# A change to a kernel

A Trainium2 kernel in raw Bass. Each change is traced through the code before it is run; then its result is given, and at the end why.

## The inputs

From the reference program:

~~~python
D_MODEL = 1024
BATCH = 1
SEQ = 256
DEPTH = 1
N_BRANCH = 3
SSM_GROUP_WIDTH = 16
SSM_GROUPS = 16
D_SSM = SSM_GROUP_WIDTH * SSM_GROUPS
SSM_STATE = 64
SSM_DT_MIN = 1e-3
SSM_DT_MAX = 1e-1
HGRN_HEADS = 4
HGRN_KDIM = 64
HGRN_VDIM = 64
D_HGRN_K = HGRN_HEADS * HGRN_KDIM
D_HGRN_V = HGRN_HEADS * HGRN_VDIM
HGRN_CHUNK = 64
MOBA_HEADS = 4
MOBA_HEAD_DIM = 64
D_MOBA = MOBA_HEADS * MOBA_HEAD_DIM
MOBA_BLOCK = 256
MOBA_TOPK = 3
MOBA_QUERY_BLOCK = 32
IN_WIDTHS = (D_SSM, D_HGRN_K, D_HGRN_K, D_HGRN_V, D_HGRN_V, D_MOBA, D_MOBA, D_MOBA, N_BRANCH * D_MODEL)
D_IN = sum(IN_WIDTHS)
N_EXPERTS = 64
TOP_K = 6
D_EXPERT = 256
D_SHARED = 256
ROUTED_SCALE = 2.5
MOE_ROW_BLOCK = 256
N_MOD = 6
EPS = 1e-6
kernel_name = 'hybrid_s5_hgrn2_moba_moe_adaln'
~~~

The reference program's inputs, by name, type and shape:

~~~text
x: float32 [1, 256, 1024]
c: float32 [1, 1024]
ada_w: float32 [1, 1024, 6144]
ada_b: float32 [1, 6144]
norm1_g: float32 [1, 1024]
w_in: float32 [1, 1024, 5120]
ssm_log_dt: float32 [1, 16]
ssm_lambda_re: float32 [1, 16, 64]
ssm_lambda_im: float32 [1, 16, 64]
ssm_b_re: float32 [1, 16, 64, 16]
ssm_b_im: float32 [1, 16, 64, 16]
ssm_c_re: float32 [1, 16, 16, 64]
ssm_c_im: float32 [1, 16, 16, 64]
ssm_d: float32 [1, 256]
ssm_w_glu: float32 [1, 256, 2048]
hgrn_lb_logits: float32 [1, 256]
hgrn_norm_g: float32 [1, 64]
hgrn_w_o: float32 [1, 256, 1024]
moba_q_norm_g: float32 [1, 64]
moba_k_norm_g: float32 [1, 64]
moba_w_o: float32 [1, 256, 1024]
w_out: float32 [1, 1024, 1024]
norm2_g: float32 [1, 1024]
router_w: float32 [1, 1024, 64]
router_bias: float32 [1, 64]
exp_w_gate: float32 [1, 64, 1024, 256]
exp_w_up: float32 [1, 64, 1024, 256]
exp_w_down: float32 [1, 64, 256, 1024]
shared_w_gate: float32 [1, 1024, 256]
shared_w_up: float32 [1, 1024, 256]
shared_w_down: float32 [1, 256, 1024]
~~~

## The kernel

This version passes the check below. Parts that the changes do not touch are left out, as marked.

~~~python
import math
from contextlib import ExitStack
import concourse.bass as bass
from concourse import mybir
F32 = mybir.dt.float32
BF16 = mybir.dt.bfloat16
I32 = mybir.dt.int32
U8 = mybir.dt.uint8
U32 = mybir.dt.uint32
ALU = mybir.AluOpType
ACT = mybir.ActivationFunctionType
AX = mybir.AxisListType
D = 1024
T = 256
PT = 128
TT = T // PT
KC = D // 128
HEADS = 4
# ... lines 19 to 26 left out
WCOLS = 6144
BLK = WCOLS // KC
# ... lines 29 to 36 left out
R_C, R_N1, R_N2, R_ADAB = 0, 8, 16, 24
# ... lines 38 to 62 stand in the diff
AT["sy"] = (ROTATE, 0)
def build(nc, a, out):
    ctx = ExitStack()
    with ctx:
        def sb(name, shape, dt=F32):
            return ctx.enter_context(nc.sbuf_tensor(name, shape, dt))
        def sem(name):
            return ctx.enter_context(nc.semaphore(name))
        ring = [sb(f"ring{n}", [128, WCOLS]) for n in range(WSLOTS)]
        ident = sb("ident", [128, 128])
        ones = sb("ones", [128, 128])
        before = sb("before", [128, 128])
# ... lines 75 to 77 left out
        iota_e = sb("iota_e", [128, E])
        rows = sb("rows", [128, 128])
# ... lines 80 to 89 stand in the diff
        sc = sb("sc", [128, 24, NSTATE_TILES])
        r3 = sb("r3", [128, 1536])
# ... lines 92 to 99 left out
        xs = sb("xs", [128, TT, D])
        hT = sb("hT", [128, KC, T])
# ... lines 102 to 105 left out
        gates = r1[:, :].rearrange("p (g t) -> p g t", g=24)
        row_i, col_i, xor_i = [act[:, 128 * n:128 * (n + 1)].bitcast(I32) for n in range(3)]
        def two(n):
# ... lines 109 to 114 stand in the diff
        s5tmp = r2[:, 4096:6656].rearrange("p (n t) -> p n t", n=5)
# ... lines 116 to 120 left out
        x1 = r2[:, 4096:6144].rearrange("p (m t) -> p m t", m=2)
        prob = act[:, 4096:4864].rearrange("p (h s) -> p h s", h=2)
        probT = r3[:, :].rearrange("p (h s) -> p h s", h=HEADS)
        qn, kn, mo = [xs[:, 0, 512 * n:512 * n + 512].rearrange("p (m t) -> p m t", m=2) if n < 2
# ... lines 125 to 131 stand in the diff
        h2T = r1[:, 3072:5120].rearrange("p (c t) -> p c t", c=8)
        hidS = hT[:, 0:2, :]
        silS = hT[:, 2:4, :]
        xe = hT[:, 4:8, :].rearrange("p c t -> p (c t)").rearrange("p (c s) -> p c s", c=8)
# ... lines 136 to 152 left out
        ps = [ctx.enter_context(nc.psum_tensor(f"bank{n}", [128, 512], F32)) for n in range(8)]
        w_full = [sem(f"w_full{n}") for n in range(WSLOTS)]
        w_free = sem("w_free")
        gu_full = [sem(f"gu_full{n}") for n in range(WSLOTS)]
        dn_full = [sem(f"dn_full{n}") for n in range(WSLOTS)]
        bank_full = [sem(f"bank_full{n}") for n in range(8)]
        bank_free = [sem(f"bank_free{n}") for n in range(8)]
        consts = sem("consts")
        small_in = sem("small_in")
        rows_ready = sem("rows_ready")
        x_in = sem("x_in")
        s5_in = sem("s5_in")
        bcast_in = sem("bcast_in")
# ... lines 166 to 171 stand in the diff
        bct_ready = sem("bct_ready")
        hT_ready, u_ready, f_exp, f_ready, logf_ready = (sem(n) for n in
                                                         ("hT_ready", "u_ready", "f_exp", "f_ready", "logf_ready"))
        vals_ready, qknorm_ready, qkT_ready = sem("vals_ready"), sem("qknorm_ready"), sem("qkT_ready")
        s5_state, s5_y, s5_tanh, s5_ready = sem("s5_state"), sem("s5_y"), sem("s5_tanh"), sem("s5_ready")
# ... lines 177 to 181 left out
        gate_ready, zs_ready, merged_ready = sem("gate_ready"), sem("zs_ready"), sem("merged_ready")
        mod_ready, diag_ready, row_ready = sem("mod_ready"), sem("diag_ready"), sem("row_ready")
        x1_ready, x1_sq, h2_ready, part_ready, h2T_ready = (sem(n) for n in
                                                            ("x1_ready", "x1_sq", "h2_ready", "part_ready", "h2T_ready"))
# ... lines 186 to 189 left out
        sel_ready, g_done, xe_full, swt_done, swt_full = (sem(n) for n in
                                                          ("sel_ready", "g_done", "xe_full", "swt_done", "swt_full"))
# ... lines 192 to 197 left out
        for s, blk in enumerate(BLOCKS):
            seen[s % WSLOTS] += 16 * n_dma.get(blk[0], 1)
            landed[blk] = (s % WSLOTS, seen[s % WSLOTS])
        def wait_full(eng, name):
            b, n = AT[name]
            eng.wait_ge(bank_full[b], n + 1)
            return ps[b]
        def free_of(name):
            return bank_free[AT[name][0]]
        @block.sync
        def _(sp):
            def w_view(w, lo, n):
                return w[:, lo:lo + n].rearrange("(c p) n -> p c n", p=128)
            def used(blk):
                if blk == ("shared", 0):
                    sp.wait_ge(acc_init, 1)
                elif blk in LAST_GROUP:
# ... lines 215 to 231 stand in the diff
                    sp.dma_start(dst[:, 0:4096].rearrange("p (c n) -> p c n", c=2),
                                 w_view(a["ssm_w_glu"][0], 0, 2 * D)).then_inc(w_full[slot], 16)
# ... lines 234 to 282 left out
        def _(pool):
            n = [0]
            def link(ins):
                n[0] += 1
                ins.then_inc(pool_seq, 1)
                pool.wait_ge(pool_seq, n[0])
# ... lines 289 to 302 left out
                               pattern=[[1, 128]], channel_multiplier=-1).then_inc(consts, 1)
# ... lines 304 to 323 stand in the diff
            e = nc.scalar
            n = [0]
            def link(ins):
                n[0] += 1
                ins.then_inc(act_seq, 1)
                act_e.wait_ge(act_seq, n[0])
            def vec(name):
                v = a[name][0]
# ... lines 332 to 341 stand in the diff
            small(R_D, 2, row(a["ssm_d"][0]))
            small(R_LB, 2, row(a["hgrn_lb_logits"][0]))
            for r, nm in ((R_QG, "moba_q_norm_g"), (R_KG, "moba_k_norm_g")):
                for k in range(2):
                    e.dma_start(rows[r:r + 1, 64 * k:64 * k + 64], a[nm][0:1, :]).then_inc(small_in, 16)
# ... lines 347 to 359 left out
            for tt in range(TT):
                if tt:
                    act_e.wait_ge(rowsq, tt)
                e.activation(tmp[:, :], xs[:, tt, :], ACT.Square, accum_out=st[:, tt:tt + 1]).then_inc(rowsq, 1)
            act_e.wait_ge(rowsq, 2)
# ... lines 365 to 377 stand in the diff
            b = wait_full(act_e, "pu")
            e.activation(flat(uT), b[:, :], ACT.Copy).then_inc(free_of("pu"), 1)
            b = wait_full(act_e, "pq")
            e.activation(flat(qT), b[:, :], ACT.Copy).then_inc(free_of("pq"), 1)
# ... lines 382 to 395 left out
            act_e.wait_ge(free_of("mq"), AT["mq"][1] + 1)
            act_e.wait_ge(vals_ready, 4)
            act_e.wait_ge(rowsq, 2)
            e.activation(tmp[:, 0:512], flat(mq), ACT.Square).then_inc(qk_sq, 1)
# ... lines 400 to 409 stand in the diff
                    lo, nn = (0, 128) if tt == 0 else (128, 256)
                    e.activation(prob[:, h % 2, lo:lo + nn], prob[:, h % 2, lo:lo + nn], ACT.Exp,
                                 bias=st[:, 8 + 2 * h + tt:9 + 2 * h + tt],
                                 accum_out=st[:, 16 + 2 * h + tt:17 + 2 * h + tt]).then_inc(sm_exp, 1)
# ... lines 414 to 446 stand in the diff
            act_e.wait_ge(qk_sq, 5)
# ... lines 448 to 453 stand in the diff
                b = wait_full(act_e, f"za{j}")
                if j >= 2:
# ... lines 456 to 467 stand in the diff
                    act_e.wait_ge(x1_sq, tt)
# ... lines 469 to 492 stand in the diff
            n_rounds = act_e.value_load(rounds_i[0:1, 0:1], min_val=1, max_val=MAX_ROUNDS)
# ... lines 494 to 503 left out
        def _(dve):
            v = nc.vector
            n = [0]
            def link(ins):
                n[0] += 1
                ins.then_inc(dve_seq, 1)
                dve.wait_ge(dve_seq, n[0])
            def mul(o, x, y):
                link(v.tensor_tensor(o, x, y, ALU.mult))
# ... lines 513 to 515 left out
                link(v.tensor_tensor(o, x, y, ALU.subtract))
# ... lines 517 to 522 stand in the diff
            b = wait_full(dve, "vt")
# ... lines 524 to 533 stand in the diff
                link(v.tensor_scalar(level_mask[:, k, :], xor_i[:, :], float(lv), None, ALU.is_ge))
# ... lines 535 to 574 left out
            for r, (x, y, op) in enumerate(((cr, ci, ALU.subtract), (ci, cr, ALU.add))):
# ... lines 576 to 578 left out
                for half_ in range(2):
                    pr = slice(64 * half_, 64 * half_ + 64)
                    link(v.tensor_tensor(bb[pr, r, :, 16 * half_:16 * half_ + 16], prod[pr], other[pr], op))
            for r in range(2):
                for half_ in range(2):
                    ins = v.tensor_scalar(pools[:, 1, r, :, 64 * half_:64 * half_ + 64], csrc[:, r, :, :],
# ... lines 585 to 590 stand in the diff
            link(v.memset(cosT[:, :, 0:1], 1.0))
            link(v.memset(sinT[:, :, 0:1], 0.0))
            w = 1
            while w < T:
# ... lines 595 to 604 left out
                mul(t3, es, es)
                mul(es, ec, es)
# ... lines 607 to 626 stand in the diff
            sub(st[:, 42:44], st[:, 42:44], st[:, 42:44])
            ts(st[:, 44:46], st[:, 42:44], -1.0, ALU.mult, 1.0, ALU.add)
            dve.wait_ge(free_of("pf"), AT["pf"][1] + 1)
# ... lines 630 to 745 left out
                              b[:, 0:256].rearrange("p (n t) -> p n t", n=2)).then_inc(free_of(f"L128{g}"), 1)
# ... lines 747 to 759 stand in the diff
            dve.wait_ge(o_sq, 3)
            link(v.reciprocal(r8, r8))
            b = wait_full(dve, "ho")
# ... lines 763 to 769 left out
            km = flat(keepm)
# ... lines 771 to 777 stand in the diff
            for j in range(KC):
                if j:
                    dve.wait_ge(merged_ready, j)
# ... lines 781 to 794 left out
            for tt in range(TT):
                for h in range(2):
# ... lines 797 to 799 left out
                    v.tensor_tensor(tmp2, b[:, :], g1row[:, cs_], ALU.mult).then_inc(free_of(f"wo{tt}{h}"), 1)
                    dve.wait_ge(free_of(f"wo{tt}{h}"), AT[f"wo{tt}{h}"][1] + 1)
                    v.tensor_tensor(x1[:, tt, cs_], x1[:, tt, cs_], tmp2, ALU.add).then_inc(x1_ready, 1)
                    dve.wait_ge(x1_ready, 2 * tt + h + 1)
# ... lines 804 to 819 stand in the diff
            flat_e = lambda z: z.rearrange("p m e -> p (m e)")
            ts(flat_e(s_r), flat_e(s_r), 1.0, ALU.add)
            v.reciprocal(flat_e(s_r), flat_e(s_r)).then_inc(free_of("rt"), 1)
# ... lines 823 to 846 left out
            v.tensor_reduce(st[:, 38:39], b[:, 128:192], AX.X, ALU.max).then_inc(free_of("ps"), 1)
# ... lines 848 to 905 left out
        def _(pe):
            def begin(name):
                b, cnt = AT[name]
                if cnt:
                    pe.wait_ge(bank_free[b], cnt)
                return ps[b]
            def end(name, ins):
                ins.then_inc(bank_full[AT[name][0]], 1)
            def block_of(blk):
                slot, cnt = landed[blk]
                pe.wait_ge(w_full[slot], cnt)
                return ring[slot]
            def view(w, width):
                return w[:, 0:KC * width].rearrange("p (c n) -> p c n", c=KC)
            pe.wait_ge(consts, 1)
            pe.wait_ge(small_in, 16 * 14)
            pe.wait_ge(rows_ready, 1)
# ... lines 923 to 944 stand in the diff
                    for tt in range(TT):
# ... lines 946 to 951 stand in the diff
                for m in range(4):
                    ins = pe.transpose(b[:, 128 * m:128 * m + 128], pools[:, r, m // 2, m % 2, :], ident[:, :])
# ... lines 954 to 957 left out
            def cols_of(b, lo, w, j):
                for c in range(KC):
                    ins = pe.matmul(b[:, lo:lo + 256], w[:, c, 128 * j:128 * j + 128], hT[:, c, :],
                                    start=(c == 0), stop=(c == KC - 1))
                return ins
# ... lines 963 to 982 left out
            w = view(block_of(("in", 2)), 512)
            for tt in range(TT):
# ... lines 985 to 997 stand in the diff
                    pe.wait_ge(free_of("bT"), AT["bT"][1] + 1)
                    pe.wait_ge(free_of("pu"), AT["pu"][1] + 1)
# ... lines 1000 to 1005 left out
            def s5_out(i):
                q, r = divmod(i, 4)
                pe.wait_ge(s5_state, 2 * i + 1)
                b = ps[AT["sy"][0]]
                for m in range(2):
                    ins = pe.matmul(b[32 * r:32 * r + 32, 256 * q:256 * q + 256], ct[:, 2 * m + q, 32 * r:32 * r + 32],
                                    s5tmp[:, 4, 256 * m:256 * m + 256], start=(m == 0), stop=(m == 1))
                if i < 7:
                    ins.then_inc(s5_state, 1)
                else:
                    end("sy", ins)
            def turn_qk(src, g):
                pe.wait_ge(qknorm_ready, 2)
                b = begin(g)
                for c in range(2):
                    for tt in range(TT):
                        ins = pe.transpose(b[:, 256 * c + 128 * tt:256 * c + 128 * tt + 128],
                                           src[:, tt, 128 * c:128 * c + 128], ident[:, :])
                end(g, ins)
# ... lines 1025 to 1052 left out
            def level(k):
                lv = 0 if k == 0 else LEVELS[k - 1]
                q_, k_ = (qT, key) if k == 0 else (qe, ke)
                if k == 0:
                    pe.wait_ge(f_ready, 1)
                    pe.wait_ge(free_of("pq"), AT["pq"][1] + 1)
                else:
                    pe.wait_ge(lv_ready, 2 * k)
                for odd, g in enumerate("ab"):
                    b = begin(f"L{lv}{g}")
                    pr = slice(64 * odd, 64 * odd + 64)
                    pairs = [(c, tt, tt) for c in range(2) for tt in range(TT)] if lv < 128 else [(0, 0, 1), (1, 0, 1)]
                    for m, (c, ks, qs) in enumerate(pairs):
                        ins = pe.matmul(b[:, 128 * m:128 * m + 128], k_[pr, c, 128 * ks:128 * ks + 128],
                                        q_[pr, c, 128 * qs:128 * qs + 128], start=True, stop=True)
                    end(f"L{lv}{g}", ins)
            for i in range(8):
                bu(i)
                if i == 1:
# ... lines 1072 to 1107 stand in the diff
            b = begin("ho")
            for h in range(HEADS):
# ... lines 1110 to 1112 left out
                pe.matmul(o0, score_h[:, n0, :], hi[:, 0, hd], start=True, stop=True)
# ... lines 1114 to 1119 stand in the diff
                for tt in range(TT):
# ... lines 1121 to 1123 left out
            glu = block_of(("glu", 0))[:, 0:4096].rearrange("p (c n) -> p c n", c=2)
            wo = block_of(("wo", 0))
# ... lines 1126 to 1130 left out
            for j in range(KC):
                for g, pair in ((f"za{j}", ((glu, j, uT), (glu, 8 + j, uT))), (f"yb{j}", ((who, j, ogT), (wmo, j, mo)))):
                    b = begin(g)
                    for m, (w, jj, x) in enumerate(pair):
                        for c in range(2):
# ... lines 1136 to 1152 stand in the diff
                    w = block_of(("out", h))[:, 0:4096].rearrange("p (c n) -> p c n", c=KC)
                    b = begin(f"wo{tt}{h}")
                    for c in range(KC):
# ... lines 1156 to 1162 stand in the diff
                for c in (2 * k, 2 * k + 1):
                    for tt in range(TT):
                        lo = 256 * (c % 2) + 128 * tt
                        ins = pe.transpose(b[:, lo:lo + 128], hp[:, tt, 128 * c:128 * c + 128], ident[:, :])
                end(f"hT{k}", ins)
            pe.wait_ge(router_in, 16)
            for k in range(4):
                pe.wait_ge(free_of(f"hT{k}"), AT[f"hT{k}"][1] + 1)
            b = begin("rt")
            for tt in range(TT):
                for c in range(KC):
                    ins = pe.matmul(b[:, E * tt:E * tt + E], h2T[:, c, 128 * tt:128 * tt + 128], router[:, c, :],
# ... lines 1175 to 1245 left out
            with pe.Fori(0, n_rounds * (E // 4)) as i:
                for k in range(2):
# ... lines 1248 to 1270 left out
                    pe.wait_ge(y0_full, p + 2)
# ... lines 1272 to 1280 stand in the diff
_INS = ["x", "c", "ada_w", "ada_b", "norm1_g", "w_in", "ssm_log_dt", "ssm_lambda_re", "ssm_lambda_im",
# ... lines 1282 to 1299 left out
~~~

## The check

Each version is built for the chip and then run in the instruction-level simulator with its race detector on. The run must end, and the outputs must be finite and agree with the reference within bounds. A version can fail by a data race, a semaphore race, a deadlock, NaN or inf, wrong values, a read of memory that it has not written, or a refusal by the build. The simulator fills memory that was never written with NaN and refuses most reads of bytes that still belong to an earlier tile.

## Change 1, to the kernel above

~~~diff
--- before.py
+++ after.py
@@ -38,25 +38,35 @@
 R_D, R_LB, R_QG, R_KG = 72, 74, 76, 77
 R_LRE, R_LIM, R_LDT, R_END = 80, 88, 96, 104
 SHIFT1, SCALE1, GATE1, SHIFT2, SCALE2, GATE2 = 0, 8, 16, 24, 32, 40
-ADA_A = [0, 1, 2]
-BLOCKS = ([("ada", n) for n in ADA_A] + [("in", n) for n in range(7)]
-          + [("ada", n) for n in range(3, 8)] + [("glu", 0), ("wo", 0)] + [("out", 0), ("out", 1), ("shared", 0)])
+ACOLS = 512
+ADA_HEAD = [0, 1, 2, 3]
+ADA_TAIL = [8, 9, 6, 7, 4, 5, 10, 11]
+ADA = ADA_HEAD + ADA_TAIL
+BLOCKS = [("ada", n) for n in ADA_HEAD] + [("in", n) for n in range(3)]
+for _n in range(4):
+    BLOCKS += [("in", 3 + _n), ("ada", ADA_TAIL[2 * _n]), ("ada", ADA_TAIL[2 * _n + 1])]
+BLOCKS += [("glu", 0), ("wo", 0), ("out", 0), ("out", 1), ("shared", 0)]
 assert len(BLOCKS) % WSLOTS == 0
-GROUPS = (["vt", "adaA"] + [f"xT{i}" for i in range(4)] + ["bT", "cT", "pu", "pq", "pf", "vg0", "vg1", "mq",
-          "kv0", "kv1"])
-ORDER = []
+ROWS_AFTER = {1: 8, 3: 9, 8: 6, 10: 7, 14: 4, 16: 5, 20: 10, 22: 11}
+COLS_AFTER = {t + 1: n for t, n in ROWS_AFTER.items()}
+GROUPS = ["vt", "ar0", "ar1", "xT0", "xT1", "ar2", "xT2", "ar3", "adaA", "xT3", "bT", "cT",
+          "pu", "pq", "pf", "vg0", "vg1", "mq", "kv0", "kv1"]
+def tile_groups(t):
+    return ([f"g{t}"] + ([f"ac{COLS_AFTER[t]}"] if t in COLS_AFTER else [])
+            + ([f"ar{ROWS_AFTER[t]}"] if t in ROWS_AFTER else []))
+LEVELS = [1, 2, 4, 8, 16, 32, 64, 128]
 for i in range(8):
-    ORDER += [f"bu{i}"] + ([f"g{i}"] if i < 6 else [])
-ORDER += ["qT", "kT", "g6", "sc0", "sc1", "g7", "sc2", "sc3", "g8", "pT0", "pT1", "g9", "pT2", "pT3", "mo",
-          "g10", "L0a", "L0b", "g11"]
-LEVELS = [1, 2, 4, 8, 16, 32, 64, 128]
-for b in LEVELS[:-1]:
-    ORDER += [f"L{b}a", f"L{b}b"]
-ORDER += ["L128a", "L128b", "adaB", "ho", "hoT"]
-GROUPS += ORDER
+    GROUPS += [f"bu{i}"] + tile_groups(i)
+    if i == 5:
+        GROUPS += ["qT", "kT"]
+GROUPS += tile_groups(8) + ["sc0", "sc1"] + tile_groups(9) + ["sc2", "sc3"] + tile_groups(10)
+GROUPS += ["pT0", "pT1"] + tile_groups(11) + ["pT2", "pT3", "mo"] + tile_groups(12) + ["L0a", "L0b"]
+for k, b in enumerate(LEVELS):
+    GROUPS += tile_groups(13 + k) + [f"L{b}a", f"L{b}b"]
+GROUPS += tile_groups(21) + tile_groups(22) + ["ho"] + tile_groups(23) + ["g1r0", "g1r1", "hoT"]
 for j in range(KC):
-    GROUPS += [f"za{j}", f"yb{j}"]
-GROUPS += ["g1r0", "g1r1", "a2r0", "a2r1", "b2r0", "b2r1", "wo00", "wo01", "wo10", "wo11", "g2r0", "g2r1"]
+    GROUPS += [f"za{j}", f"yb{j}"] + (["g2r0", "g2r1"] if j == 5 else [])
+GROUPS += ["wo00", "wo01", "wo10", "wo11"]
 GROUPS += [f"hT{i}" for i in range(4)] + ["rt", "sh0", "ps", "sh1"]
 ROTATE = 7
 AT = {name: (n % ROTATE, n // ROTATE) for n, name in enumerate(GROUPS)}
@@ -80,10 +90,11 @@
         log_dt = sb("log_dt", [128, 2])
         eps = sb("eps", [128, 1])
         cols = sb("cols", [128, R_END])
-        cond = sb("cond", [128, KC])
+        cond = sb("cond", [128, KC, 32])
         mod = sb("mod", [128, 48])
         a1 = sb("a1", [128, KC])
         a2 = sb("a2", [128, KC])
+        perm = sb("perm", [128, 3, KC])
         bias_row = sb("bias_row", [128, E])
         hg_gain = sb("hg_gain", [128, HD])
         st = sb("st", [128, 64])
@@ -109,6 +120,7 @@
             return act[:, 512 * n:512 * (n + 1)].rearrange("p (m t) -> p m t", m=2)
         uT, qT, key, logf, cum64, cumall, hi, hg, mq, mk, mv, keepm = [two(n) for n in range(12)]
         ogT = logf
+        arow = [act[:, 1024 + ACOLS * n:1024 + ACOLS * (n + 1)] for n in range(4)]
         flat = lambda v: v.rearrange("p m t -> p (m t)")
         cosT = r2[:, 0:2048].rearrange("p (i t) -> p i t", i=8)
         sinT = r2[:, 2048:4096].rearrange("p (i t) -> p i t", i=8)
@@ -125,7 +137,7 @@
                       else xs[:, 1, 0:512].rearrange("p (m t) -> p m t", m=2) for n in range(3)]
         tmp = sb("tmp", [128, 1024])
         tmp2 = xs[:, 1, 512:1024]
-        g1row, a2row, b2row, g2row = [act[:, 1024 * n:1024 * (n + 1)] for n in range(4)]
+        g1row, g2row = act[:, 2048:3072], act[:, 3072:4096]
         diag = r2[:, 0:1024].rearrange("p (c t) -> p c t", c=8)
         hp = xs
         parts = [r1[:, 1024 * n:1024 * (n + 1)].bitcast(BF16).rearrange("p (m t) -> p m t", m=2) for n in range(3)]
@@ -166,6 +178,7 @@
         router_in = sem("router_in")
         x_again = sem("x_again")
         dve_seq, act_seq, pool_seq = sem("dve_seq"), sem("act_seq"), sem("pool_seq")
+        perm_in, arow_ready, cond_zero = sem("perm_in"), sem("arow_ready"), sem("cond_zero")
         cond_ready, rowsq, xn_ready = sem("cond_ready"), sem("rowsq"), sem("xn_ready")
         theta_ready, trig_ready = sem("theta_ready"), sem("trig_ready")
         bc_ready = sem("bc_ready")
@@ -215,17 +228,20 @@
                     b, cnt = AT[LAST_GROUP[blk]]
                     sp.wait_ge(bank_full[b], cnt + 1)
                 else:
-                    sp.wait_ge(w_free, [0, 1, 3, 4, 5, 6].index(blk[1]) + 1)
+                    sp.wait_ge(bank_full[AT[f"ar{blk[1]}"][0]], AT[f"ar{blk[1]}"][1] + 1)
+            sp.dma_start(xs[:, :, :], a["x"][0].rearrange("(m p) d -> p m d", p=PT)).then_inc(x_in, 16)
             ada, win, wout = a["ada_w"][0], a["w_in"][0], a["w_out"][0]
             for s, (kind, n) in enumerate(BLOCKS):
                 slot = s % WSLOTS
                 if s >= WSLOTS:
                     used(BLOCKS[s - WSLOTS])
+                if s == 2:
+                    sp.wait_ge(small_in, 16 * 14)
                 dst = ring[slot]
                 if kind in ("ada", "in"):
                     w = ada if kind == "ada" else win
-                    lo = BLK * n if kind == "ada" or n < 2 else (1536 if n == 2 else 2048 + BLK * (n - 3))
-                    width = 512 if (kind, n) == ("in", 2) else BLK
+                    width = ACOLS if kind == "ada" or n == 2 else BLK
+                    lo = ACOLS * n if kind == "ada" else (BLK * n if n <= 2 else 2048 + BLK * (n - 3))
                     sp.dma_start(dst[:, 0:KC * width].rearrange("p (c n) -> p c n", c=KC),
                                  w_view(w, lo, width)).then_inc(w_full[slot], 16)
                 elif kind == "glu":
@@ -304,20 +320,34 @@
             link(pool.memset(causal[:, :], 0.0))
             pool.affine_select(out=causal[:, :], in_=causal[:, :], compare_op=ALU.is_ge, fill=NEG, base=0,
                                pattern=[[-1, 128]], channel_multiplier=1).then_inc(consts, 1)
+            for k, src in enumerate((a["ada_b"][0][128 * SCALE2:128 * SCALE2 + D], a["ada_b"][0][128 * SHIFT2:128 * SHIFT2 + D],
+                                     a["norm2_g"][0])):
+                pool.dma_start(perm[:, k, :], src.rearrange("(p c) -> p c", c=KC)).then_inc(perm_in, 16)
             pool.wait_ge(s5_ready, 1)
             pool.dma_start(x1, a["x"][0].rearrange("(m p) d -> p m d", p=PT)).then_inc(x_again, 16)
-            for k, (src, lo, last) in enumerate(((mod, GATE1, "g1r1"), (a2, 0, "a2r1"), (mod, SHIFT2, "b2r1"),
-                                                 (mod, GATE2, "g2r1"))):
+            pool.wait_ge(perm_in, 48)
+            pool.wait_ge(free_of("ac9"), AT["ac9"][1] + 1)
+            for h, g in enumerate(("ac8", "ac9")):
+                pool.wait_ge(free_of(g), AT[g][1] + 1)
+            link(pool.tensor_tensor(a2[:, :], mod[:, SCALE2:SCALE2 + 8], perm[:, 0, :], ALU.add))
+            link(pool.tensor_scalar(out=a2[:, :], in0=a2[:, :], scalar1=1.0, scalar2=None, op0=ALU.add))
+            pool.tensor_tensor(a2[:, :], a2[:, :], perm[:, 2, :], ALU.mult).then_inc(mod_ready, 1)
+            for src, bias, gs in ((SHIFT2, perm[:, 1, :], ("ac6", "ac7")),
+                                  (GATE1, cols[:, R_ADAB + GATE1:R_ADAB + GATE1 + 8], ("ac4", "ac5")),
+                                  (GATE2, cols[:, R_ADAB + GATE2:R_ADAB + GATE2 + 8], ("ac10", "ac11"))):
+                for g in gs:
+                    pool.wait_ge(free_of(g), AT[g][1] + 1)
+                pool.tensor_tensor(mod[:, src:src + 8], mod[:, src:src + 8], bias, ALU.add).then_inc(mod_ready, 1)
+            for k, lo in enumerate((GATE1, GATE2)):
                 if k == 0:
-                    pool.wait_ge(mod_ready, 2)
+                    pool.wait_ge(mod_ready, 4)
                     pool.wait_ge(score_ready, 1)
                 else:
-                    prev = ("g1r1", "a2r1", "b2r1")[k - 1]
-                    pool.wait_ge(bank_full[AT[prev][0]], AT[prev][1] + 1)
+                    pool.wait_ge(bank_full[AT["g1r1"][0]], AT["g1r1"][1] + 1)
                 for c in range(KC):
-                    pool.tensor_scalar(out=diag[:, c, :], in0=ident[:, :], scalar1=src[:, lo + c:lo + c + 1],
+                    pool.tensor_scalar(out=diag[:, c, :], in0=ident[:, :], scalar1=mod[:, lo + c:lo + c + 1],
                                        scalar2=None, op0=ALU.mult).then_inc(diag_ready, 1)
-            pool.wait_ge(x1_ready, 4)
+            pool.wait_ge(merged_ready, KC)
             pool.dma_start(router, a["router_w"][0].rearrange("(p c) n -> p c n", c=KC)).then_inc(router_in, 16)
         @block.scalar
         def _(act_e):
@@ -332,10 +362,8 @@
                 return v
             def small(lo, cnt, src):
                 e.dma_start(rows[lo:lo + cnt, :], src).then_inc(small_in, 16)
-            x_t = a["x"][0].rearrange("(m p) d -> p m d", p=PT)
             row = lambda v: v.rearrange("(r p) -> r p", p=128)
             small(R_C, 8, row(a["c"][0]))
-            e.dma_start(xs[:, :, :], x_t).then_inc(x_in, 16)
             small(R_ADAB, 48, row(a["ada_b"][0]))
             small(R_N1, 8, row(a["norm1_g"][0]))
             small(R_N2, 8, row(a["norm2_g"][0]))
@@ -365,13 +393,21 @@
             act_e.wait_ge(consts, 1)
             e.activation(st[:, 4:6], st[:, 0:2], ACT.Sqrt, bias=eps[:, :], scale=1.0 / D).then_inc(rowsq, 1)
             act_e.wait_ge(cond_ready, 1)
-            e.activation(cond[:, :], cols[:, R_C:R_C + 8], ACT.Silu).then_inc(cond_ready, 1)
+            act_e.wait_ge(cond_zero, 1)
+            e.activation(cond[:, :, 0:1], cols[:, R_C:R_C + 8].unsqueeze(2), ACT.Silu).then_inc(cond_ready, 1)
             link(e.activation(sc[:, 0, :], cols[:, R_LDT:R_LDT + 8], ACT.Exp))
             e.activation(st[:, 40:42], cols[:, R_LB:R_LB + 2], ACT.Exp, bias=0.0).then_inc(theta_ready, 1)
+            def take_rows(n, dst):
+                b = wait_full(act_e, f"ar{n}")
+                e.activation(dst, b[:, :], ACT.Copy).then_inc(free_of(f"ar{n}"), 1)
+            for n in ADA_HEAD[0:2]:
+                take_rows(n, arow[n])
             act_e.wait_ge(theta_ready, 3)
             e.activation(sc[:, 4, :], sc[:, 1, :], ACT.Exp).then_inc(trig_ready, 1)
             e.activation(sc[:, 5, :], sc[:, 2, :], ACT.Sin).then_inc(trig_ready, 1)
             e.activation(sc[:, 6, :], sc[:, 3, :], ACT.Sin).then_inc(trig_ready, 1)
+            for n in ADA_HEAD[2:4]:
+                take_rows(n, arow[n])
             for g, dst in (("bT", bt), ("cT", ct)):
                 b = wait_full(act_e, g)
                 e.activation(dst[:, :, :].rearrange("p a b -> p (a b)"), b[:, :], ACT.Copy).then_inc(free_of(g), 1)
@@ -400,10 +436,19 @@
             e.activation(tmp[:, 512:1024], flat(mk), ACT.Square).then_inc(qk_sq, 1)
             act_e.wait_ge(qk_sq, 4)
             e.activation(st[:, 48:64], st[:, 48:64], ACT.Sqrt, bias=eps[:, :], scale=1.0 / HD).then_inc(qk_sq, 1)
-            def gate_tile(k):
-                b = wait_full(act_e, f"g{k}")
-                e.activation(gates[:, 2 * k:2 * k + 2, :].rearrange("p g t -> p (g t)"), b[:, :], ACT.Tanh,
-                             scale=0.5).then_inc(free_of(f"g{k}"), 1)
+            def gate_tile(t):
+                b = wait_full(act_e, f"g{t}")
+                e.activation(gates[:, t, :], b[:, 0:256], ACT.Tanh, scale=0.5).then_inc(free_of(f"g{t}"), 1)
+                if t in COLS_AFTER:
+                    nn = COLS_AFTER[t]
+                    b = wait_full(act_e, f"ac{nn}")
+                    if nn in (6, 7, 8, 9):
+                        pr, lo = slice(64 * (nn % 2), 64 * (nn % 2) + 64), SHIFT2 if nn < 8 else SCALE2
+                        e.activation(mod[pr, lo:lo + 8], b[pr, 0:8], ACT.Copy).then_inc(free_of(f"ac{nn}"), 1)
+                    else:
+                        e.activation(mod[:, 4 * nn:4 * nn + 4], b[:, 0:4], ACT.Copy).then_inc(free_of(f"ac{nn}"), 1)
+                if t in ROWS_AFTER:
+                    take_rows(ROWS_AFTER[t], tmp2)
             def softmax(h):
                 act_e.wait_ge(sm_max, 2 * h + 2)
                 for tt in range(TT):
@@ -414,33 +459,40 @@
             def level_exp(k):
                 act_e.wait_ge(lv_arg, 2 * (k + 1))
                 e.activation(expo, expo, ACT.Exp).then_inc(lv_exp, 1)
-            for k in range(6):
-                gate_tile(k)
-            for g, dst, col in (("qT", qn, 2), ("kT", kn, 3)):
+            def turned_qk():
                 act_e.wait_ge(qknorm_ready, 3)
-                b = wait_full(act_e, g)
-                e.activation(flat(dst), b[:, :], ACT.Copy, scale=st[:, col:col + 1]).then_inc(free_of(g), 1)
-            gate_tile(6)
+                for g, dst, col in (("qT", qn, 2), ("kT", kn, 3)):
+                    b = wait_full(act_e, g)
+                    e.activation(flat(dst), b[:, :], ACT.Copy, scale=st[:, col:col + 1]).then_inc(free_of(g), 1)
+            def turned_probs(h):
+                b = wait_full(act_e, f"pT{h}")
+                e.activation(probT[:, h, :], b[:, 0:384], ACT.Copy).then_inc(free_of(f"pT{h}"), 1)
+            for i in range(8):
+                gate_tile(i)
+                if i == 5:
+                    turned_qk()
+            gate_tile(8)
             act_e.wait_ge(s5_y, 1)
             e.activation(s5tmp[:, 2, :], s5tmp[:, 1, :], ACT.Tanh, scale=math.sqrt(2 / math.pi)).then_inc(s5_tanh, 1)
+            gate_tile(9)
             softmax(0)
             softmax(1)
-            gate_tile(7)
+            gate_tile(10)
+            turned_probs(0)
+            turned_probs(1)
             softmax(2)
+            gate_tile(11)
             softmax(3)
-            gate_tile(8)
-            for h in range(HEADS):
-                b = wait_full(act_e, f"pT{h}")
-                e.activation(probT[:, h, :], b[:, 0:384], ACT.Copy).then_inc(free_of(f"pT{h}"), 1)
-                if h == 1:
-                    gate_tile(9)
+            turned_probs(2)
+            turned_probs(3)
             b = wait_full(act_e, "mo")
             e.activation(flat(mo), b[:, :], ACT.Copy).then_inc(free_of("mo"), 1)
-            gate_tile(10)
-            level_exp(0)
-            gate_tile(11)
-            for k in range(1, len(LEVELS)):
+            gate_tile(12)
+            for k in range(len(LEVELS)):
                 level_exp(k)
+                gate_tile(13 + k)
+            gate_tile(21)
+            gate_tile(22)
             act_e.wait_ge(free_of("vg1"), AT["vg1"][1] + 1)
             e.activation(keepm.rearrange("p m t -> p (m t)"), flat(hg), ACT.Tanh, scale=0.5).then_inc(o_silu, 1)
             b = wait_full(act_e, "ho")
@@ -448,6 +500,12 @@
             e.activation(tmp[:, 0:512], b[:, :], ACT.Square).then_inc(o_sq, 1)
             act_e.wait_ge(o_sq, 2)
             e.activation(st[:, 48:56], st[:, 48:56], ACT.Sqrt, bias=eps[:, :], scale=1.0 / HD).then_inc(o_sq, 1)
+            gate_tile(23)
+            def take_row(r, dst):
+                for h in range(2):
+                    b = wait_full(act_e, f"{r}{h}")
+                    e.activation(dst[:, 512 * h:512 * h + 512], b[:, :], ACT.Copy).then_inc(free_of(f"{r}{h}"), 1)
+            take_row("g1r", g1row)
             b = wait_full(act_e, "hoT")
             e.activation(flat(ogT), b[:, :], ACT.Copy).then_inc(free_of("hoT"), 1)
             for j in range(KC):
@@ -456,12 +514,8 @@
                     act_e.wait_ge(merged_ready, j - 1)
                 e.activation(tmp2[:, 256 * (j % 2):256 * (j % 2) + 256], b[:, 256:512], ACT.Tanh,
                              scale=0.5).then_inc(zs_ready, 1)
-            for r, dst in (("g1r", g1row), ("a2r", a2row), ("b2r", b2row)):
-                for h in range(2):
-                    if r == "g1r" and h == 0:
-                        act_e.wait_ge(merged_ready, KC)
-                    b = wait_full(act_e, f"{r}{h}")
-                    e.activation(dst[:, 512 * h:512 * h + 512], b[:, :], ACT.Copy).then_inc(free_of(f"{r}{h}"), 1)
+                if j == 5:
+                    take_row("g2r", g2row)
             for tt in range(TT):
                 act_e.wait_ge(x1_ready, 2 * (tt + 1))
                 if tt:
@@ -469,24 +523,28 @@
                 e.activation(tmp[:, :], x1[:, tt, :], ACT.Square, accum_out=st[:, 32 + tt:33 + tt]).then_inc(x1_sq, 1)
             act_e.wait_ge(x1_sq, 2)
             e.activation(st[:, 34:36], st[:, 32:34], ACT.Sqrt, bias=eps[:, :], scale=1.0 / D).then_inc(x1_sq, 1)
-            for h in range(2):
-                b = wait_full(act_e, f"g2r{h}")
-                e.activation(g2row[:, 512 * h:512 * h + 512], b[:, :], ACT.Copy).then_inc(free_of(f"g2r{h}"), 1)
             for tt in range(TT):
                 act_e.wait_ge(h2_ready, tt + 1)
                 e.activation(parts[0][:, tt, :], hp[:, tt, :], ACT.Copy).then_inc(part_a, 1)
-            for k in range(4):
+            act_e.wait_ge(mod_ready, 4)
+            for k in (0, 2):
                 b = wait_full(act_e, f"hT{k}")
-                e.activation(h2T[:, 2 * k:2 * k + 2, :].rearrange("p c t -> p (c t)"), b[:, :],
-                             ACT.Copy).then_inc(free_of(f"hT{k}"), 1)
+                for c in (2 * k, 2 * k + 1):
+                    lo = 256 * (c % 2)
+                    ins = e.activation(h2T[:, c, :], b[:, lo:lo + 256], ACT.Identity,
+                                       bias=mod[:, SHIFT2 + c:SHIFT2 + c + 1], scale=a2[:, c:c + 1])
+                ins.then_inc(free_of(f"hT{k}"), 1)
             b = wait_full(act_e, "rt")
             e.activation(s_r.rearrange("p m e -> p (m e)"), b[:, 0:128], ACT.Exp, scale=-1.0).then_inc(r_exp, 1)
             b = wait_full(act_e, "sh0")
             e.activation(silS.rearrange("p c t -> p (c t)"), b[:, :], ACT.Silu).then_inc(free_of("sh0"), 1)
             def take_half(pair, h):
                 act_e.wait_ge(g_done, 2 * pair + h + 1)
-                e.activation(xe[:, 4 * h:4 * h + 4, :].rearrange("p c s -> p (c s)"), ps[4 + h][:, :],
-                             ACT.Copy).then_inc(xe_full, 1)
+                for cc in range(4):
+                    c = 4 * h + cc
+                    ins = e.activation(xe[:, c, :], ps[4 + h][:, 128 * cc:128 * cc + 128], ACT.Identity,
+                                       bias=mod[:, SHIFT2 + c:SHIFT2 + c + 1], scale=a2[:, c:c + 1])
+                ins.then_inc(xe_full, 1)
             take_half(0, 0)
             take_half(0, 1)
             act_e.wait_ge(rounds_ready, 1)
@@ -517,6 +575,11 @@
             def ts(o, x, s1, op0, s2=None, op1=None):
                 link(v.tensor_scalar(o, x, s1, s2, op0, op1) if op1 is not None
                      else v.tensor_scalar(o, x, s1, None, op0))
+            v.memset(cond[:, :, :], 0.0).then_inc(cond_zero, 1)
+            dve.wait_ge(rowsq, 3)
+            link(v.reciprocal(st[:, 6:8], st[:, 4:6]))
+            for tt in range(TT):
+                v.tensor_scalar(xs[:, tt, :], xs[:, tt, :], st[:, 6 + tt:7 + tt], None, ALU.mult).then_inc(xn_ready, 1)
             dve.wait_ge(small_in, 16 * 14)
             v.tensor_copy(rows[R_LDT:R_LDT + 8, :].rearrange("i (g p) -> i g p", g=2),
                           log_dt[R_LDT:R_LDT + 8, :].unsqueeze(2).to_broadcast([8, 2, 64])).then_inc(rows_ready, 1)
@@ -524,10 +587,6 @@
             v.tensor_copy(cols[:, :], b[:, 0:R_END]).then_inc(cond_ready, 1)
             dve.wait_ge(cond_ready, 1)
             v.tensor_copy(par[:, 0:1], cols[:, 0:1]).then_inc(free_of("vt"), 1)
-            dve.wait_ge(rowsq, 3)
-            link(v.reciprocal(st[:, 6:8], st[:, 4:6]))
-            for tt in range(TT):
-                v.tensor_scalar(xs[:, tt, :], xs[:, tt, :], st[:, 6 + tt:7 + tt], None, ALU.mult).then_inc(xn_ready, 1)
             dve.wait_ge(consts, 7)
             link(v.tensor_tensor(xor_i[:, :], row_i[:, :], col_i[:, :], ALU.bitwise_xor))
             for k, lv in enumerate(LEVELS[:-1]):
@@ -585,6 +644,20 @@
                                           par[:, half_:half_ + 1], -1.0 if r else 1.0, ALU.mult, ALU.mult)
                     link(ins)
             v.tensor_copy(par[:, 2:3], par[:, 0:1]).then_inc(bc_ready, 1)
+            b = wait_full(dve, "adaA")
+            v.tensor_tensor(mod[:, 0:16], b[:, 0:16], cols[:, R_ADAB:R_ADAB + 16], ALU.add).then_inc(free_of("adaA"), 1)
+            dve.wait_ge(free_of("adaA"), AT["adaA"][1] + 1)
+            ts(a1[:, :], mod[:, SCALE1:SCALE1 + 8], 1.0, ALU.add)
+            mul(a1[:, :], a1[:, :], cols[:, R_N1:R_N1 + 8])
+            for k in range(4):
+                b = wait_full(dve, f"xT{k}")
+                for c in (2 * k, 2 * k + 1):
+                    ins = v.tensor_scalar(hT[:, c, :], b[:, 256 * (c % 2):256 * (c % 2) + 256], a1[:, c:c + 1],
+                                          mod[:, SHIFT1 + c:SHIFT1 + c + 1], ALU.mult, ALU.add)
+                    if c % 2:
+                        ins.then_inc(free_of(f"xT{k}"), 1)
+                    else:
+                        ins.then_inc(hT_ready, 1)
             ec, es, t2, t3 = (sc[:, k, :] for k in (18, 19, 20, 21))
             link(v.tensor_copy(ec, cs))
             link(v.tensor_copy(es, sn))
@@ -607,20 +680,6 @@
                 sub(ec, t2, t3)
                 add(es, es, es)
                 w *= 2
-            b = wait_full(dve, "adaA")
-            v.tensor_tensor(mod[:, 0:18], b[:, 0:18], cols[:, R_ADAB:R_ADAB + 18], ALU.add).then_inc(free_of("adaA"), 1)
-            dve.wait_ge(free_of("adaA"), AT["adaA"][1] + 1)
-            ts(a1[:, :], mod[:, SCALE1:SCALE1 + 8], 1.0, ALU.add)
-            mul(a1[:, :], a1[:, :], cols[:, R_N1:R_N1 + 8])
-            for k in range(4):
-                b = wait_full(dve, f"xT{k}")
-                for c in (2 * k, 2 * k + 1):
-                    ins = v.tensor_scalar(hT[:, c, :], b[:, 256 * (c % 2):256 * (c % 2) + 256], a1[:, c:c + 1],
-                                          mod[:, SHIFT1 + c:SHIFT1 + c + 1], ALU.mult, ALU.add)
-                    if c % 2:
-                        ins.then_inc(free_of(f"xT{k}"), 1)
-                    else:
-                        ins.then_inc(hT_ready, 1)
             e1 = st[:, 40:42]
             link(v.reciprocal(st[:, 42:44], e1))
             mul(st[:, 42:44], st[:, 42:44], e1)
@@ -747,13 +806,6 @@
             dve.wait_ge(free_of("L64b"), AT["L64b"][1] + 1)
             v.tensor_tensor(score_h, score_h, upto[:, :].unsqueeze(1).to_broadcast([128, 8, 128]),
                             ALU.mult).then_inc(score_ready, 1)
-            b = wait_full(dve, "adaB")
-            v.tensor_tensor(mod[:, 18:48], b[:, 0:30], cols[:, R_ADAB + 18:R_ADAB + 48],
-                            ALU.add).then_inc(free_of("adaB"), 1)
-            dve.wait_ge(free_of("adaB"), AT["adaB"][1] + 1)
-            v.tensor_scalar(a2[:, :], mod[:, SCALE2:SCALE2 + 8], 1.0, None, ALU.add).then_inc(mod_ready, 1)
-            dve.wait_ge(mod_ready, 1)
-            v.tensor_tensor(a2[:, :], a2[:, :], cols[:, R_N2:R_N2 + 8], ALU.mult).then_inc(mod_ready, 1)
             dve.wait_ge(o_sq, 1)
             r8 = st[:, 48:56]
             v.tensor_reduce(r8, tmp[:, 0:512].rearrange("p (h d) -> p h d", d=HD), AX.X, ALU.add).then_inc(o_sq, 1)
@@ -771,7 +823,8 @@
             link(v.scalar_tensor_tensor(out=km, in0=km, scalar=1.0, in1=flat(hg), op0=ALU.add, op1=ALU.mult))
             v.scalar_tensor_tensor(out=tmp[:, 0:512], in0=km, scalar=0.5, in1=tmp[:, 0:512], op0=ALU.mult,
                                    op1=ALU.mult).then_inc(o_ready, 1)
-            dve.wait_ge(free_of("g11"), AT["g11"][1] + 1)
+            for t in range(24):
+                dve.wait_ge(free_of(f"g{t}"), AT[f"g{t}"][1] + 1)
             for k in range(3):
                 g8 = gates[:, 8 * k:8 * k + 8, :].rearrange("p g t -> p (g t)")
                 link(v.tensor_scalar(g8, g8, 0.5, 0.5, ALU.mult, ALU.add))
@@ -804,16 +857,17 @@
             dve.wait_ge(x1_sq, 3)
             link(v.reciprocal(st[:, 34:36], st[:, 34:36]))
             for tt in range(TT):
-                for r in ("a2r1", "b2r1"):
-                    dve.wait_ge(free_of(r), AT[r][1] + 1)
-                for r in ("a2r0", "b2r0"):
-                    dve.wait_ge(free_of(r), AT[r][1] + 1)
-                link(v.scalar_tensor_tensor(out=tmp[:, :], in0=x1[:, tt, :], scalar=st[:, 34 + tt:35 + tt],
-                                            in1=a2row, op0=ALU.mult, op1=ALU.mult))
-                nat = lambda z: z.rearrange("t (p c) -> t p c", c=KC)
-                v.tensor_tensor(hp[:, tt, :].rearrange("t (c p) -> t p c", c=KC), nat(tmp[:, :]), nat(b2row),
-                                ALU.add).then_inc(h2_ready, 1)
-                dve.wait_ge(h2_ready, tt + 1)
+                v.tensor_scalar(hp[:, tt, :].rearrange("t (c p) -> t p c", c=KC),
+                                x1[:, tt, :].rearrange("t (p c) -> t p c", c=KC), st[:, 34 + tt:35 + tt], None,
+                                ALU.mult).then_inc(h2_ready, 1)
+            dve.wait_ge(mod_ready, 4)
+            for k in (1, 3):
+                b = wait_full(dve, f"hT{k}")
+                for c in (2 * k, 2 * k + 1):
+                    lo = 256 * (c % 2)
+                    ins = v.tensor_scalar(h2T[:, c, :], b[:, lo:lo + 256], a2[:, c:c + 1],
+                                          mod[:, SHIFT2 + c:SHIFT2 + c + 1], ALU.mult, ALU.add)
+                ins.then_inc(free_of(f"hT{k}"), 1)
             v.memset(pos_all[:, :, :], -1.0)
             link(v.memset(w_all[:, :, :], 0.0))
             dve.wait_ge(r_exp, 1)
@@ -923,22 +977,27 @@
             b = begin("vt")
             end("vt", pe.transpose(b[:, 0:R_END], rows[0:R_END, :], ident[0:R_END, 0:R_END]))
             pe.wait_ge(cond_ready, 2)
-            def ada_block(name, blk, first):
-                w = view(block_of(blk), BLK)
-                b = ps[AT[name][0]]
-                for j in range(BLK // 128):
-                    col = blk[1] * (BLK // 128) + j - first
+            def ada_rows(n):
+                w = view(block_of(("ada", n)), ACOLS)
+                b = begin(f"ar{n}")
+                for c in range(KC):
+                    q = c % 4
+                    ins = pe.matmul(b[32 * q:32 * q + 32, :], cond[:, c, :], w[:, c, :], start=(c < 4), stop=(c >= 4),
+                                    skip_group_check=True)
+                end(f"ar{n}", ins)
+            def ada_cols(n):
+                pe.wait_ge(free_of(f"ar{n}"), AT[f"ar{n}"][1] + 1)
+                b = begin(f"ac{n}")
+                if n in (6, 7, 8, 9):
                     for c in range(KC):
-                        ins = pe.matmul(b[:, col:col + 1], w[:, c, 128 * j:128 * j + 128], cond[:, c:c + 1],
-                                        start=(c == 0), stop=(c == KC - 1))
-                return ins
-            begin("adaA")
-            for m in ADA_A:
-                ins = ada_block("adaA", ("ada", m), 0)
-                if m < 2:
-                    ins.then_inc(w_free, 1)
-            end("adaA", ins)
-            for k in range(4):
+                        ins = pe.matmul(b[64 * (n % 2):64 * (n % 2) + 64, c:c + 1], tmp2[:, c:ACOLS:KC], ones[:, 0:1],
+                                        start=True, stop=True)
+                else:
+                    for c in range(4):
+                        ins = pe.matmul(b[:, c:c + 1], tmp2[:, 128 * c:128 * c + 128], ones[:, 0:1],
+                                        start=True, stop=True)
+                end(f"ac{n}", ins)
+            def turn_x(k):
                 b = begin(f"xT{k}")
                 pe.wait_ge(xn_ready, 2)
                 for c in (2 * k, 2 * k + 1):
@@ -946,6 +1005,21 @@
                         lo = 256 * (c % 2) + 128 * tt
                         ins = pe.transpose(b[:, lo:lo + 128], xs[:, tt, 128 * c:128 * c + 128], ident[:, :])
                 end(f"xT{k}", ins)
+            ada_rows(0)
+            ada_rows(1)
+            turn_x(0)
+            turn_x(1)
+            ada_rows(2)
+            turn_x(2)
+            ada_rows(3)
+            b = begin("adaA")
+            for n in ADA_HEAD:
+                pe.wait_ge(free_of(f"ar{n}"), AT[f"ar{n}"][1] + 1)
+                for c in range(4):
+                    ins = pe.matmul(b[:, 4 * n + c:4 * n + c + 1], arow[n][:, 128 * c:128 * c + 128], ones[:, 0:1],
+                                    start=True, stop=True)
+            end("adaA", ins)
+            turn_x(3)
             pe.wait_ge(bc_ready, 1)
             for r, g in enumerate(("bT", "cT")):
                 b = begin(g)
@@ -985,13 +1059,14 @@
                 b = begin(f"kv{tt}")
                 ins = tokens_of(b, 0, tt, w, 0, 512)
                 end(f"kv{tt}", ins)
-            def gate_tile(k):
-                b = begin(f"g{k}")
-                for m in range(2):
-                    t = 2 * k + m
-                    w = view(block_of(("in", 3 + t // 6)), BLK)
-                    ins = cols_of(b, 256 * m, w, t % 6)
-                end(f"g{k}", ins)
+            def gate_tile(t):
+                b = begin(f"g{t}")
+                w = view(block_of(("in", 3 + t // 6)), BLK)
+                end(f"g{t}", cols_of(b, 0, w, t % 6))
+                if t in COLS_AFTER:
+                    ada_cols(COLS_AFTER[t])
+                if t in ROWS_AFTER:
+                    ada_rows(ROWS_AFTER[t])
             def bu(i):
                 if i == 0:
                     pe.wait_ge(free_of("cT"), AT["cT"][1] + 1)
@@ -1072,36 +1147,31 @@
                     begin("sy")
                 if i >= 1:
                     s5_out(i - 1)
-                if i < 6:
-                    gate_tile(i)
-            turn_qk(mq, "qT")
-            turn_qk(mk, "kT")
-            gate_tile(6)
+                gate_tile(i)
+                if i == 5:
+                    turn_qk(mq, "qT")
+                    turn_qk(mk, "kT")
+            gate_tile(8)
+            s5_out(7)
             scores(0)
             scores(1)
-            s5_out(7)
-            gate_tile(7)
+            gate_tile(9)
             scores(2)
             scores(3)
-            gate_tile(8)
+            gate_tile(10)
             turn_probs(0)
             turn_probs(1)
-            gate_tile(9)
+            gate_tile(11)
             turn_probs(2)
             turn_probs(3)
             attend()
-            gate_tile(10)
+            gate_tile(12)
             level(0)
-            gate_tile(11)
-            for k in range(1, len(LEVELS)):
-                level(k)
-            level(len(LEVELS))
-            begin("adaB")
-            for m in range(3, 8):
-                ins = ada_block("adaB", ("ada", m), 18)
-                if m < 7:
-                    ins.then_inc(w_free, 1)
-            end("adaB", ins)
+            for k in range(len(LEVELS)):
+                gate_tile(13 + k)
+                level(k + 1)
+            gate_tile(21)
+            gate_tile(22)
             pe.wait_ge(score_ready, 1)
             pe.wait_ge(free_of("L128b"), AT["L128b"][1] + 1)
             pe.wait_ge(vals_ready, 2)
@@ -1114,6 +1184,16 @@
                 pe.matmul(o1, score_x[:, nx, :], hi[:, 0, hd], start=True, stop=False)
                 ins = pe.matmul(o1, score_h[:, n0 + 1, :], hi[:, 1, hd], start=False, stop=True)
             end("ho", ins)
+            gate_tile(23)
+            def rows_from(r, k):
+                for h in range(2):
+                    b = begin(f"{r}{h}")
+                    for c in range(4):
+                        pe.wait_ge(diag_ready, 8 * k + 4 * h + c + 1)
+                        ins = pe.matmul(b[:, 128 * c:128 * c + 128], ones[:, :], diag[:, 4 * h + c, :],
+                                        start=True, stop=True)
+                    end(f"{r}{h}", ins)
+            rows_from("g1r", 0)
             pe.wait_ge(o_ready, 1)
             b = begin("hoT")
             for c in range(2):
@@ -1136,17 +1216,8 @@
                             ins = pe.matmul(b[:, 256 * m:256 * m + 256], w[:, c, 128 * jj:128 * jj + 128], x[:, c, :],
                                             start=(c == 0), stop=(c == 1))
                     end(g, ins)
-            def rows_from(r, k):
-                for h in range(2):
-                    b = begin(f"{r}{h}")
-                    for c in range(4):
-                        pe.wait_ge(diag_ready, 8 * k + 4 * h + c + 1)
-                        ins = pe.matmul(b[:, 128 * c:128 * c + 128], ones[:, :], diag[:, 4 * h + c, :],
-                                        start=True, stop=True)
-                    end(f"{r}{h}", ins)
-            rows_from("g1r", 0)
-            rows_from("a2r", 1)
-            rows_from("b2r", 2)
+                if j == 5:
+                    rows_from("g2r", 1)
             pe.wait_ge(merged_ready, KC)
             for tt in range(TT):
                 for h in range(2):
@@ -1156,7 +1227,6 @@
                         ins = pe.matmul(b[:, :], merged[:, c, 128 * tt:128 * tt + 128], w[:, c, :],
                                         start=(c == 0), stop=(c == KC - 1))
                     end(f"wo{tt}{h}", ins)
-            rows_from("g2r", 3)
             for k in range(4):
                 b = begin(f"hT{k}")
                 pe.wait_ge(h2_ready, 2)
@@ -1272,9 +1342,9 @@
                     scatter_half(0)
                     pe.wait_ge(y1_full, p + 2)
                     scatter_half(1).then_inc(acc_done, 1)
-LAST_GROUP = {("ada", 2): "adaA", ("in", 0): "pf", ("in", 1): "mq", ("in", 2): "kv1", ("ada", 7): "adaB",
+LAST_GROUP = {("in", 0): "pf", ("in", 1): "mq", ("in", 2): "kv1",
               ("glu", 0): "yb7", ("wo", 0): "yb7", ("out", 0): "wo11", ("out", 1): "wo11"}
-LAST_GROUP.update({("in", 3 + _n): f"g{3 * _n + 2}" for _n in range(4)})
+LAST_GROUP.update({("in", 3 + _n): f"g{6 * _n + 5}" for _n in range(4)})
 LAST_FREE = [0] * 8
 for _name, (_b, _n) in AT.items():
     LAST_FREE[_b] = max(LAST_FREE[_b], _n + 1)
~~~

### Trace

1. Hunks in order.
- Constants: ADA blocks of 512 columns, a new BLOCKS list, and GROUPS with ar*, ac*, one gate tile per group and g1r/g2r moved.
- Buffers: `cond` [128,8,32], new `perm`, `arow` in act[1024:3072], `g1row` at act[2048:3072], `g2row` unchanged. New semaphores are perm_in, arow_ready and cond_zero.
- Sync: the x load, `used` by ar-full, a small_in wait at s=2.
- Pool: perm loads, bias adds, a2, two diag rounds, an earlier router load.
- Scalar: take_rows, per-tile gates, ac copies, reordered softmax and probs, h2T and xe with scale and bias.
- Vector: norm moved first, adaA/xT before trig doubling, adaB gone, hp unmodulated, half of h2T.
- Tensor: ada_rows, ada_cols, turn_x, reordering. LAST_GROUP is redefined.

2. Blocks. The count is 4+3+12+5 = 24. WSLOTS is not printed. It must divide 20 and 24, so it is 4 or 2; take 4. Slots: s=7 in3, 8 ada8, 9 ada9, 10 in4, 11 ada6, 12 ada7, 13 in5, 14 ada4, 15 ada5, 16 in6, 17 ada10, 18 ada11, 19 glu. Can a load wait on a later use? s=11 waits g5; s=14 waits g11, which needs s=10..12 only; s=17 waits g17, which needs 13..16; s=20 waits g23, which needs 17 and 18. Each dependency points backwards. With ("in",3+n) mapped to `g{6 * _n + 5}`, tiles 0..5 use in3, as `3 + t // 6` gives. An ada slot is freed by its ar bank_full, raised by the last matmul reading it.

3. ada_rows numbers. c=0..3 start in quadrants 0..3, and c=4..7 accumulate in the same quadrants. Do the interleaved starts clear each other? The Trainium skill's PSUM page makes the zero region one bank times the written quadrants, and M=32 touches one quadrant, so no. All 128 partitions by 512 columns are written because `cond` has 32 columns. The zero columns come from `v.memset(cond[:, :, :], 0.0)`, ordered before the Silu by `cond_zero`; the matmuls wait `cond_ready` 2. Rows 0, 32, 64 and 96 hold partials, and the ones product sums them.

4. ada_cols. For n=4, 5, 10, 11 the destination `4 * nn` is 16, 20, 40, 44: GATE1 and GATE2. For n=6, lhsT is columns c, c+8, ..., 64 of them, landing on partitions 0..63; n=7 fills 64..127. Partition p, column c then holds element 8p+c of SHIFT2 (3072 = 512·6); n=8, 9 do SCALE2 (4096 = 512·8). `perm` uses "(p c)", the same order, and hp puts x1 column 8p+c at 128c+p. The copies read only b[pr,0:8] or b[:,0:4], all written.

5. tmp2 reuse. t=1 writes ar8 to tmp2, t=2 waits ac8 full before t=3 writes ar9; t=20 ar10, t=21 ac10, t=22 ar11, t=23 ac11, then zs writes tmp2. The PE side waits `free_of(ar n)` first. The x transposes of xs end before g1 is full. Whether an unprinted Vector line uses tmp2 meanwhile cannot be read.

6. arow. act[1024:3072] is key, logf, cum64, cumall. The PE reads it in adaA, before pf; the values derived from pf are produced after pf. Aliases in the left-out buffer lines are not visible. row_i..xor_i end at column 384.

7. Start-up deadlock? Vector: memset, rowsq 3, norm, small_in, rows_ready, vt. rowsq needs only x and consts. PE: vt 0, ar0 1, ar1 2, xT0 3, xT1 4, ar2 5, xT2 6, ar3 7 (bank 0, needs vt free), adaA 8 (bank 1, needs ar0 free), xT3 9 (bank 2, needs ar1). Scalar takes ar0 and ar1, passes theta_ready 3, then takes ar2 and ar3. Vector reaches bc_ready before its adaA wait, with trig_ready raised before ar2 is taken. bT (bank 3) waits xT0, freed after adaA. No cycle.

8. Middle rotation. ...g7 g8 ar6 sc0 sc1 g9 ac6 sc2 sc3 g10 ar7 pT0 pT1 g11 ac7 pT2. s5_out(7) precedes sc0, so Scalar's s5_y wait after g8 is served. ar7 needs sc0 free; ac7 needs sc2 free, and Scalar does softmax(2) before its g11/ac7. turned_probs(0) now precedes softmax(2). prob's two buffers need the PE's transpose of head 0, issued after g10/ar7, whose needs come earlier.

9. Levels. ar4 takes g12's bank, L2a takes L0a's, ac4 takes L1a's, ar5 takes L2a's, ac5 takes L4a's. Scalar reaches level_exp(2) before gate 15 and level_exp(3) before gate 16, so Vector has what freeing L1 and L2 should need. The tail ac10 takes L64a's bank, g23 L128a's, ac11 L128b's, g1r0 g21's. These are already drained by then.

10. turn_qk now sits at i=5, before bu(6), and waits `qknorm_ready` 2. If Vector normalised q and k after all eight state scans, this would hang. The Vector order is left out. Scalar's qk sqrt is issued before its gate tiles, which agrees with an early normalisation but does not prove it.

11. Pool. ac8/ac9 free, then the a2 chain with `link`; the last op raises mod_ready to 1, then three adds reach 4. cols was written long before s5_ready. diag waits mod_ready 4 and score_ready 1. mod_ready 4 needs ac11, drained at Scalar's gate 23, while PE issues g23/ac11 before g1r0. The second diag waits g1r1 full, so the PE has finished reading. GpSimd touches no PSUM here.

12. Rows. g1row overwrites cum64/cumall after g1r full, which follows score_ready. g2row overwrites hi/hg: PE read hi in ho before, and Vector's hg read ends at o_ready, waited before hoT. g2r0 takes yb2's bank and g2r1 za3's; both drain before Scalar's j=5 stop. The two g2r groups match their GROUPS place.

13. adaB's mod_ready waits disappeared. Their readers, a2 and mod, now wait mod_ready 4 on Scalar and Vector. The router load waits merged_ready 8 instead of x1_ready 4; its buffer is unprinted. g1row left act[0:1024], so a router there would now clear uT after za7, a plausible reason.

14. h2T and xe. PE waits all four hT frees. Scalar's first activation in each pair has no increment; ScalarE is described as strict FIFO, and the second carries it. Empty expert slots now hold the shift instead of zero, finite, and a scatter by zero selection drops them. The dropped h2_ready wait is met through part_a and the hT full semaphores. Growth is 992 B + 96 B per partition.

15. Weighing. No printed line yields a fault. The riskiest new access is the shared tmp2 staging, closed by `b = wait_full(act_e, f"ac{nn}")`; the largest unseen risk is turn_qk before bu(6), a hang if it fails. The forecast is a pass.

Verdict before the run: it passes the check (chance of passing: 71 in 100).

### Result

The version passed the check.

## Why change 1 passed

A near version failed with a data race:

~~~text
PsumBankConflict: PSUM bank conflict (core 0): Activation READ(bank4) and the earlier DVE READ(bank4) both use PSUM bank 4, partitions 0-31, and nothing orders them: the earlier instruction is DVE instruction #431 and engine Activation is only synchronized with DVE instructions through #430.
[cut]
~~~

From that version to this one:

~~~diff
--- before.py
+++ after.py
@@ -527,11 +527,12 @@
                 act_e.wait_ge(h2_ready, tt + 1)
                 e.activation(parts[0][:, tt, :], hp[:, tt, :], ACT.Copy).then_inc(part_a, 1)
-            for k in range(4):
+            act_e.wait_ge(mod_ready, 4)
+            for k in (0, 2):
                 b = wait_full(act_e, f"hT{k}")
-                if k == 0:
-                    act_e.wait_ge(mod_ready, 4)
-                c = 2 * k + 1
-                e.activation(h2T[:, c, :], b[:, 256:512], ACT.Identity, bias=mod[:, SHIFT2 + c:SHIFT2 + c + 1],
-                             scale=a2[:, c:c + 1]).then_inc(free_of(f"hT{k}"), 1)
+                for c in (2 * k, 2 * k + 1):
+                    lo = 256 * (c % 2)
+                    ins = e.activation(h2T[:, c, :], b[:, lo:lo + 256], ACT.Identity,
+                                       bias=mod[:, SHIFT2 + c:SHIFT2 + c + 1], scale=a2[:, c:c + 1])
+                ins.then_inc(free_of(f"hT{k}"), 1)
             b = wait_full(act_e, "rt")
             e.activation(s_r.rearrange("p m e -> p (m e)"), b[:, 0:128], ACT.Exp, scale=-1.0).then_inc(r_exp, 1)
@@ -861,9 +862,11 @@
                                 ALU.mult).then_inc(h2_ready, 1)
             dve.wait_ge(mod_ready, 4)
-            for k in range(4):
+            for k in (1, 3):
                 b = wait_full(dve, f"hT{k}")
-                c = 2 * k
-                v.tensor_scalar(h2T[:, c, :], b[:, 0:256], a2[:, c:c + 1], mod[:, SHIFT2 + c:SHIFT2 + c + 1],
-                                ALU.mult, ALU.add).then_inc(h2T_ready, 1)
+                for c in (2 * k, 2 * k + 1):
+                    lo = 256 * (c % 2)
+                    ins = v.tensor_scalar(h2T[:, c, :], b[:, lo:lo + 256], a2[:, c:c + 1],
+                                          mod[:, SHIFT2 + c:SHIFT2 + c + 1], ALU.mult, ALU.add)
+                ins.then_inc(free_of(f"hT{k}"), 1)
             v.memset(pos_all[:, :, :], -1.0)
             link(v.memset(w_all[:, :, :], 0.0))
@@ -1236,5 +1239,4 @@
             for k in range(4):
                 pe.wait_ge(free_of(f"hT{k}"), AT[f"hT{k}"][1] + 1)
-            pe.wait_ge(h2T_ready, 4)
             b = begin("rt")
             for tt in range(TT):
~~~

The easiest place to break was the evacuation of the `hT` banks, now shared by two engines. In GROUPS, hT0 to hT3 have indices 123 to 126, so modulo 7 they occupy banks 4, 5, 6 and 0. The passing version gives each bank one reader: Activation takes `for k in (0, 2):` (banks 4 and 6), DVE takes `for k in (1, 3):` (banks 5 and 0). The last read of each pair increments `free_of(f"hT{k}")`, and PE waits for all four before `rt`.

The near version ran both engines over `for k in range(4):`, with Activation reading `b[:, 256:512]` and DVE reading `b[:, 0:256]` of the same bank. Both waited for that bank to be full and for `mod_ready` 4, and neither wait ordered the two reads. The message names Activation and DVE reads of bank 4. That is likely the hT0 pair, as hT0 is in bank 4 and the differing lines split exactly those reads.

The deciding rule is in both the message and the Trainium skill's PSUM page: two engines may not use one bank and 32-partition quadrant at once, even for reads of disjoint columns. The page says the chip raises `PSUM_COLLISION` and colliding reads mostly return wrong data. A chip run of either version is not run.

The trace in hindsight. No step decided it. Step 14 checked "PE waits all four hT frees" but never asked whether two engines read one hT bank, so the real risk was left unexamined.

Step 2 says of WSLOTS "so it is 4 or 2"; 1 also divides 20 and 24. It also says g17 "needs 13..16"; block 16 is `("in", 6)`, first used by g18, so g17 needs blocks only through 15.

Step 10's doubt over `qknorm_ready` before bu(6) rested on left-out lines; the pass settles it for the simulator. The same holds for the unseen uses of tmp2 in step 5, the aliases in step 6 and the Vector order in step 9. Step 13's reason why the router load may now wait on `merged_ready`, earlier than `x1_ready` 4, is a guess.

To carry over. When a change splits the draining of PSUM tiles between ScalarE and VectorE, check that each bank and quadrant has one reader at a time, or a wait between the readers; disjoint columns do not separate them.
